# A change to a kernel

A Trainium2 kernel in raw Bass. Each change is traced through the code before it is run; then its result is given, and at the end why.

## The inputs

From the reference program:

~~~python
D_MODEL = 1024
BATCH = 1
SEQ = 512
DEPTH = 1
DEC_BATCH = 1
DEC_SEQ = 64
PAST_LEN = 512
CHUNK = 64
SSM_WIDTH = D_MODEL
SSM_GROUP = 16
SSM_GROUPS = SSM_WIDTH // SSM_GROUP
SSM_STATE = 64
N_HEADS = 16
HEAD_DIM = 64
N_KV_HEADS = 4
Q_PER_KV = N_HEADS // N_KV_HEADS
ATT_WIDTH = N_HEADS * HEAD_DIM
KV_WIDTH = N_KV_HEADS * HEAD_DIM
WINDOW = 128
WIN_CHUNKS = WINDOW // CHUNK
N_MEM = 256
X_HEADS = 4
X_HEAD_DIM = D_MODEL // X_HEADS
X_WIDTH = X_HEADS * X_HEAD_DIM
D_FF = 4 * D_MODEL
EPS = 1e-6
NEG_INF = -1e30
OFF_Q = SSM_WIDTH
OFF_K = OFF_Q + ATT_WIDTH
OFF_V = OFF_K + KV_WIDTH
OFF_GS = OFF_V + KV_WIDTH
OFF_GA = OFF_GS + D_MODEL
IN_WIDTH = OFF_GA + D_MODEL
kernel_name = "hybrid_s5_swa_streaming_step"
~~~

The reference program's inputs, by name, type and shape:

~~~text
x_prompt: float32 [1, 512, 1024]
x_sample: float32 [1, 64, 1024]
mem_prompt: float32 [1, 256, 1024]
cache_win_k: float32 [1, 1, 128, 4, 64]
cache_win_v: float32 [1, 1, 128, 4, 64]
state_ssm_re: float32 [1, 1, 64, 64]
state_ssm_im: float32 [1, 1, 64, 64]
cache_mem_k: float32 [1, 1, 256, 4, 256]
cache_mem_v: float32 [1, 1, 256, 4, 256]
norm_mix_pre: float32 [1, 1024]
norm_mix_post: float32 [1, 1024]
w_in: float32 [1, 1024, 4608]
ssm_a_re: float32 [1, 64, 64]
ssm_a_im: float32 [1, 64, 64]
ssm_log_dt: float32 [1, 64]
ssm_b_re: float32 [1, 64, 64, 16]
ssm_b_im: float32 [1, 64, 64, 16]
ssm_c_re: float32 [1, 64, 16, 64]
ssm_c_im: float32 [1, 64, 16, 64]
ssm_d: float32 [1, 1024]
w_glu: float32 [1, 1024, 1024]
attn_sinks: float32 [1, 16]
p_ssm: float32 [1, 1024, 1024]
p_att: float32 [1, 1024, 1024]
w_out: float32 [1, 1024, 1024]
norm_x_pre: float32 [1, 1024]
norm_x_post: float32 [1, 1024]
norm_mem: float32 [1, 1024]
w_xq: float32 [1, 1024, 1024]
w_xk: float32 [1, 1024, 1024]
w_xv: float32 [1, 1024, 1024]
w_xo: float32 [1, 1024, 1024]
norm_ff_pre: float32 [1, 1024]
norm_ff_post: float32 [1, 1024]
w_ff1: float32 [1, 1024, 4096]
w_ff2: float32 [1, 4096, 1024]
~~~

## The kernel

This version passes the check below. Parts that the changes do not touch are left out, as marked.

~~~python
import math
from contextlib import ExitStack
import concourse.bass as bass
from concourse import mybir
F32 = mybir.dt.float32
F32R = mybir.dt.float32r
I32 = mybir.dt.int32
ACT = mybir.ActivationFunctionType
ALU = mybir.AluOpType
AX = mybir.AxisListType
P = 128
D = 1024
KT = D // P
TP, TS = 512, 64
TT = TP + TS
# ... lines 16 to 21 left out
PAIRS = 32
# ... lines 23 to 30 left out
C3 = TWO_PI - C1 - C2
T_Z, T_PATT, T_GLU, T_PSSM, T_WOUT = 0, 36, 44, 52, 60
T_XK, T_XV, T_XQ, T_XO, T_FF = 68, 76, 84, 92, 100
# ... lines 34 to 39 stand in the diff
            "ssm_d")
class Chain:
    def __init__(self, eng, sem):
        self.eng, self.sem, self.base, self.k, self.i, self.per = eng, sem, 0, 0, None, 0
# ... lines 44 to 54 left out
def build(nc, a):
    ds = bass.ds
    ctx = ExitStack()
    with ctx:
        def at(off, name, shape, dt=F32):
            with ExitStack() as s:
                if off:
                    s.enter_context(nc.sbuf_tensor(f"below_{name}", [P, off // 4], F32))
                return s.enter_context(nc.sbuf_tensor(name, shape, dt))
# ... lines 64 to 77 left out
        fin = at(2528, "fin", [P, 2, PAIRS, 2])
        init = at(3040, "init", [P, 2, PAIRS])
        a4init = at(3296, "a4init", [P, 2, PAIRS])
# ... lines 81 to 104 left out
        Q0 = Z0 + 8 * TT * 4
        q4 = at(Q0, "q4", [P, 4, TT // CH, 2 * CH])
        K0 = Z0 + 16 * TT * 4
        xin = at(Q0, "xin", [P, 5, D])
        xn = at(Z0, "xn", [P, 2, D])
        xsq = [at(X0 + i * 4096, f"xsq{i}", [P, D]) for i in range(4)] + [at(N0, "xsq4", [P, D])]
        craw = at(Q0 + 20480, "craw", [P, 2, 8, HD])
        st5 = at(Q0 + 24576, "st5", [PAIRS, 5, P])
        vecs = at(Q0 + 27136, "vecs", [64, P])
# ... lines 114 to 121 left out
        btab = nxt("btab", [P, 2, 16, PAIRS])
        ctab = nxt("ctab", [P, 2, PAIRS, 16])
        pw = nxt("pw", [P, 2, 5, PAIRS])
# ... lines 125 to 128 left out
        dz = at(off[0], "dz", [P, 32, PAIRS])
# ... lines 130 to 136 left out
        braw = at(off[0], "braw", [PAIRS, 2, P, 16])
# ... lines 138 to 151 left out
        fb = at(N0 + 4 * TT * 4, "fb", [P, 2, SB, PAIRS])
        npwi = at(N0 + 4 * TT * 4 + 1024, "npwi", [P, 5, PAIRS])
        thl = at(N0 + 4 * TT * 4 + 1664, "thl", [P, 3, PAIRS])
# ... lines 155 to 172 left out
        fout = nxt("fout", [PAIRS, 4, P])
# ... lines 174 to 177 left out
        m1 = at(Q0, "m1", [P, KT, TT])
# ... lines 179 to 209 left out
        xT = at(Q0, "xT", [P, 4, D])
# ... lines 211 to 214 left out
        fL = at(A0 + KT * (TT + TS) * 4, "fL", [P, KT, TP], F32R)
        g1 = at(N0, "g1", [P, D])
        g2 = at(N0 + 4096, "g2", [P, D])
# ... lines 218 to 224 stand in the diff
        stmp = at(Z0 + 34816 + 4608, "stmp", [P, 4, HT])
        p_1 = at(N0 + 9216, "p_1", [P, HT])
        p_16 = at(N0 + 10368, "p_16", [P, HT])
# ... lines 228 to 234 left out
        sp_ = ctx.enter_context(nc.psum_tensor("sp", [P, 4, 512], F32))
# ... lines 236 to 253 left out
        def sem(name):
            return ctx.enter_context(nc.semaphore(name))
# ... lines 256 to 262 left out
        w_loaded = [sem(f"w_loaded{s}") for s in range(5)]
# ... lines 264 to 274 left out
        wl_done = sem("wl_done")
        gemm_done = sem("gemm_done")
        evac_act = sem("evac_act")
        evac_dve = sem("evac_dve")
        in_h = sem("in_h")
        in_l = sem("in_l")
# ... lines 281 to 287 stand in the diff
        xh_done = sem("xh_done")
        xl_done = sem("xl_done")
        g_ps = sem("g_ps")
        g_cp = sem("g_cp")
        st_ps = sem("st_ps")
# ... lines 293 to 299 stand in the diff
        xtab_cp = sem("xtab_cp")
        toep_cp = sem("toep_cp")
        u_stored = sem("u_stored")
# ... lines 303 to 305 left out
        y_loaded = sem("y_loaded")
        xm_cp = sem("xm_cp")
# ... lines 308 to 314 stand in the diff
        h_ready = sem("h_ready")
        y_ps = sem("y_ps")
# ... lines 317 to 374 left out
        xnr_ready = sem("xnr_ready")
# ... lines 376 to 378 left out
        th_ready = sem("th_ready")
        yh_ready = sem("yh_ready")
# ... lines 381 to 387 stand in the diff
        kept = sem("kept")
        joined = sem("joined")
# ... lines 390 to 418 left out
        ROW_BANKS = ({0: sp_[:, 0:2], 1: sp_[:, 0:2], "h": sp_[:, 2:4], 2: sp_[:, 0:2], 3: sp_[:, 2:4]},
# ... lines 420 to 422 left out
        def raw_slot(t):
            if t >= T_FF + 16 and (t - T_FF) % 16 < 8:
# ... lines 425 to 435 stand in the diff
            return n + 16 * seven_done(n)
# ... lines 437 to 447 stand in the diff
            return {"RA": (0, 0, 8), "T1": (2, 0, 4), "T3": (2, 4, 8), "T2": (1, 0, 4), "RB1": (3, 0, 4),
                    "T4": (3 if p % 2 else 1, 4, 8)}[name]
        def operand_source(p, name):
            if name == "RA":
# ... lines 452 to 462 stand in the diff
            return out22_done, 4 * (q - 1) + p + 1
        def out_done(g, c, u):
# ... lines 465 to 467 left out
            n = order.index(u)
# ... lines 469 to 488 left out
        ACT_BEFORE = {T_Z: 0, T_PATT: 36, T_GLU: 36, T_PSSM: 44, T_XK: 44, T_XQ: 52}
        DVE_BEFORE = {T_Z: 0, T_PATT: 0, T_GLU: 8, T_PSSM: 8, T_WOUT: 16, T_XK: 16, T_XQ: 16, T_XO: 24, T_FF: 24}
        block = ctx.enter_context(nc.Block())
        @block.sync
        def _(sp):
            def load_w(t, s, src):
                if not isinstance(t, int):
                    sp.wait_ge(wl_done, t - 1)
                elif t >= 2:
                    assert s == raw_slot(t)
                    sp.wait_ge(wl_done, slot_free(t))
                sp.dma_start(wraw[s][:], src).then_inc(w_loaded[s], 16)
            for i, (t0, n) in enumerate(tok):
                src = a["x_prompt"][0, t0:t0 + n, :] if i < 4 else a["x_sample"][0]
                sp.dma_start(xin[0:n, i, :], src).then_inc(x_loaded[i], 16)
# ... lines 504 to 508 left out
            for i, name in enumerate(("ssm_a_re", "ssm_a_im", None, "state_ssm_re", "state_ssm_im")):
                if name:
                    src = a[name][0] if len(a[name].shape) == 3 else a[name][0, 0]
                    sp.dma_start(st5[:, i, :], src.rearrange("(r g) p -> r (g p)", g=2)).then_inc(st5_loaded, 16)
            sp.dma_start(dz[0:PAIRS, 31, 0:2], a["ssm_log_dt"][0].rearrange("(r g) -> r g", g=2)).then_inc(st5_loaded, 16)
# ... lines 514 to 520 left out
            with nc.allow_non_contiguous_dma(reason="16 sinks, once"):
                for j in range(2):
                    for par in range(2):
                        src = a["attn_sinks"][0].rearrange("(r j p) -> j p r", j=2, p=2)[j, par]
                        sp.dma_start(sink[64 * j:64 * j + 64, par::2], src.partition_broadcast(64)).then_inc(sink_loaded, 16)
# ... lines 526 to 540 left out
                            sp.dma_start(z[r:r + 16, m, :].rearrange("k (s c) -> k s c", s=SB),
                                         y_away[m, 64 * jj:64 * jj + 64, (2 * b + g) * NB:(2 * b + g + 1) * NB]
                                         .rearrange("(s k) c -> k s c", k=16)).then_inc(y_loaded, 16)
# ... lines 544 to 550 stand in the diff
                if t >= 19 and (t - 16) % 3 == 0:
                    m = (t - 16) // 3
                    sp.wait_ge(y_ps, m)
# ... lines 554 to 556 left out
            for t0, name in ((T_PATT, "p_att"), (T_GLU, "w_glu"), (T_PSSM, "p_ssm"), (T_WOUT, "w_out"), (T_XK, "w_xk"),
                             (T_XV, "w_xv"), (T_XQ, "w_xq"), (T_XO, "w_xo")):
                for j in range(8):
                    if t0 in (T_WOUT, T_XK, T_XV, T_XO):
                        c, i, w = j // 4, j % 4, raw_slot(t0 + j)
                        if t0 + j == T_XK + 4:
                            sp.wait_ge(gemm_done, T_XK)
                        else:
                            sp.wait_ge(wl_done, slot_free(t0 + j))
                        sp.dma_start(wraw[w][:].rearrange("p (k a) c -> p k (a c)", k=2),
                                     w_of[name][:, 2 * i:2 * i + 2, 512 * c:512 * c + 512]).then_inc(w_loaded[w], 16)
# ... lines 568 to 622 left out
                    if t0 == T_XQ and j == 5:
                        sp.wait_ge(xnr_ready, 5)
                        sp.dma_start(smv[:], a["cache_mem_v"][0, 0].rearrange("(m p) h d -> p m (h d)", p=P)).then_inc(smv_loaded, 16)
            for q in range(QUARTERS):
                for j in range(8):
                    t = T_FF + 16 * q + j
                    src = w_of["w_ff1"][:, :, 1024 * q + j * P:1024 * q + (j + 1) * P]
                    if q == 0:
                        load_w(t, j % 2, src)
# ... lines 632 to 648 stand in the diff
                for j in range(8):
# ... lines 650 to 657 stand in the diff
                        sp.wait_ge(wl_done, operand_at(q, 3, "T4"))
                        sp.dma_start(xT[:], x2_away[:]).then_inc(x2_back, 16)
                    sp.dma_start(wraw[j % 2][:].rearrange("p (k a) c -> p k (a c)", k=2),
                                 w_ff2[:, 8 * q + 2 * i:8 * q + 2 * i + 2, 512 * c:512 * c + 512]).then_inc(w_loaded[j % 2], 16)
# ... lines 662 to 671 left out
        @block.gpsimd
        def _(pool):
# ... lines 674 to 690 left out
            def bk(ap, shape):
                return ap.unsqueeze(len(ap.shape)).broadcast_to(shape)
            def phase_args(m):
                sh = [P, PB, NB]
                th = bk(thl[:, 0, ds(PB * m, PB)], sh)
                tl = bk(thl[:, 1, ds(PB * m, PB)], sh)
                ci = cidx[:].unsqueeze(1).broadcast_to(sh)
# ... lines 698 to 704 left out
                g.tensor_tensor(e0, e0, e1, ALU.add).then_inc(earg_ready, 1)
            def in_table(m):
# ... lines 707 to 709 left out
                for c, (f0, f1, op) in enumerate(((0, 1, ALU.subtract), (1, 0, ALU.add))):
                    for i, (f, b) in enumerate(((f0, 0), (f1, 1))):
                        fa = fb[:, f, :, ds(PB * m, PB)].rearrange("p s j -> p j s").unsqueeze(3).broadcast_to(sh)
                        ba = btab[:, b, :, ds(PB * m, PB)].rearrange("p k j -> p j k").unsqueeze(2).broadcast_to(sh)
# ... lines 714 to 718 left out
            def out_table(m):
# ... lines 720 to 724 left out
                for c, (f0, f1, op) in enumerate(sets):
                    for i, (f, b) in enumerate((f0, f1)):
                        fa = f[:, :, ds(PB * m, PB)].rearrange("p s j -> p j s").unsqueeze(3).broadcast_to(sh)
                        ca = ctab[:, b, ds(PB * m, PB), :].unsqueeze(2).broadcast_to(sh)
# ... lines 729 to 735 left out
            def e_table(m):
                if m >= 2:
                    pool.wait_ge(h_ready, m - 1)
                pool.wait_ge(trig_ready, m + 1)
                e0 = earg[:, 0].rearrange("p (j c) -> p j c", j=PB)
# ... lines 741 to 751 stand in the diff
                    phase_args(m)
                out_table(m)
                e_table(m)
# ... lines 755 to 770 left out
                pool.wait_ge(kx_ready, half + 3)
            for n in range(9):
                pool.wait_ge(rden_ready, n + 1)
# ... lines 774 to 806 stand in the diff
                else:
                    pool.wait_ge(ff2_evac, 37 + u)
                g.tensor_tensor(o_tile(u, c), o_tile(u, 0) if c == 0 else s_tile(u), gff[:, 512 * c:512 * c + 512], ALU.mult) \
# ... lines 810 to 818 left out
        @block.scalar
        def _(act):
            seq = Chain(act, act_seq)
            s_ = nc.scalar
            def split_h(t, j):
                if isinstance(t, int):
                    w = raw_slot(t)
                    act.wait_ge(w_loaded[w], 16 * raw_uses(t))
                else:
                    w = j % 2
                    act.wait_ge(w_loaded[w], 8 * (t - w) + 16)
                if not isinstance(t, int):
                    act.wait_ge(gemm_done, t - 3)
                elif t >= T_FF + 16 and 8 <= (t - T_FF) % 16 < 11:
                    act.wait_ge(gemm_done, product_at((t - T_FF) // 16, 3, ("RA1", "T2", "T3")[(t - T_FF) % 16 - 8]))
                elif t >= 4 and t != T_FF + 2:
# ... lines 835 to 870 left out
            def cut_h(dst, src):
                n_raw[0] += 1
                act.wait_ge(raw_ready, n_raw[0])
                s_.activation(dst, src, ACT.Copy).then_inc(in_h, 1)
            def evac_z(t, j):
# ... lines 876 to 881 left out
                elif t < 2:
# ... lines 883 to 886 left out
                elif t < 8:
                    s_.activation(z[:, t, :].rearrange("p (s h c) -> p h c s", s=SB, h=2),
                                  result(j).rearrange("p h (c s) -> p h c s", s=SB), ACT.Copy).then_inc(evac_act, 1)
# ... lines 890 to 896 stand in the diff
                seq(last)
                last = s_.activation(turns[:], turns[:], ACT.Identity, bias=magic[:, 1:2])
                if m < 2:
                    last.then_inc(turns_ready, 1)
            def products(m):
                act.wait_ge(e_ready, m)
                for i in range(2):
                    for j in range(PB):
                        last = s_.activation(earg[:, i, j * NB:(j + 1) * NB], cidx[:], ACT.Copy,
                                             scale=thl[:, i, PB * m + j:PB * m + j + 1])
                last.then_inc(turns_ready, 1)
            def trig(m):
                act.wait_ge(earg_ready, m + 1)
                if m >= 2:
                    act.wait_ge(h_ready, m - 1)
                for j in range(PB):
                    s_.activation(rho[m % 2][:, j, :], cmask[:], ACT.Copy, scale=thl[:, 2, PB * m + j:PB * m + j + 1])
# ... lines 914 to 917 left out
            for t in range(8):
                split_h(t + AHEAD, t + AHEAD)
                if t == 0:
                    evac_z(0, 0)
                    act.wait_ge(st_ps, 1)
                    s_.activation(dz[:, 0:5, :], sp_[:, 3, 0:160].rearrange("p (i r) -> p i r", i=5), ACT.Copy).then_inc(st_cp, 1)
# ... lines 924 to 926 left out
                if t == 1:
                    act.wait_ge(st_ps, 2)
                    for c in range(2):
                        for q in range(2):
                            src = sp_[0:64, 2 * c + q, :].rearrange("p (r g k) -> p g r k", g=2, k=16)
                            for h in range(2):
                                last = s_.activation(ctab[64 * h:64 * h + 64, c, 16 * q:16 * q + 16, :], src[:, h], ACT.Copy)
                    last.then_inc(st_cp, 1)
                    act.wait_ge(st_cp, 2)
                    s_.activation(dz[:, 5], dz[:, 2], ACT.Exp).then_inc(disc_a, 1)
# ... lines 937 to 943 stand in the diff
                    s_.activation(dz[:, 12], dz[:, 9], ACT.Sin, scale=-0.5, bias=halfpi[:, 0:1]).then_inc(disc_a, 1)
                if t >= 2:
                    evac_z(t, t)
# ... lines 947 to 1056 left out
            s_.activation(fout[:], sp_[0:PAIRS, :, KV + P:512], ACT.Copy).then_inc(va_cp, 1)
# ... lines 1058 to 1148 left out
            def square_out(g, c, u, n):
                act.wait_ge(*out_done(g, c, u))
                src = out_tile(g, c, u)
                done, i = ((ss0_ready, 0), (ss1_ready, 1))[c]
                s_.activation(ndump[g][0:src.shape[0], 0:512], src, ACT.Square, accum_out=stat(i, u)).then_inc(done, 1)
# ... lines 1154 to 1204 left out
            for j in range(16):
# ... lines 1206 to 1208 left out
                if j in (6, 7, 12, 13):
                    key_copy((6, 7, 12, 13).index(j))
# ... lines 1211 to 1213 left out
                if j in (1, 4, 9, 10, 14):
                    n = (1, 4, 9, 10, 14).index(j)
# ... lines 1216 to 1323 left out
                  .then_inc(root5_ready, 1)
            def operand_h(q, p, name):
                if name in ("RA", "RB1"):
# ... lines 1327 to 1333 stand in the diff
                    act.wait_ge(gemm_done, g_count(T_FF + 16 * q))
                elif p:
                    act.wait_ge(gemm_done, product_at(q, p - 1, "RA1" if name == "RA" else name))
                else:
                    act.wait_ge(gemm_done, g_count(T_FF + 16 * q - {"RA": 3, "T2": 2, "T4": 2, "T1": 1, "T3": 1, "RB1": 0}[name]))
                i, k0, k1 = operand_place(p, name)
                s_.activation(wH[i][:, k0:k1, :], operand_source(p, name), ACT.Copy).then_inc(wh_done, 1)
            def keep(q, p, name):
                product, dst, bank, use = {"p1": ("RA0", p_1, 0, "12"), "p16": ("T2", p_16, 0, "11"),
                                           "p5": ("T1", p_5, 2, "21")}[name]
                act.wait_ge(gemm_done, product_at(q, p, product))
                if 4 * q + p > 4:
                    act.wait_ge(joined, join_at(q, p, use)[1] - 3)
                s_.activation(dst[:], PAIR_BANK[p % 2][bank], ACT.Copy).then_inc(kept, 1)
            def out_22(q, p):
                act.wait_ge(gemm_done, product_at(q, p, "T4"))
                s_.activation(raw[:, 0, HT:TT], PAIR_BANK[p % 2][0], ACT.Relu).then_inc(out22_done, 1)
# ... lines 1351 to 1364 left out
            def sum_h(i):
# ... lines 1366 to 1368 left out
                src = (sq, raw, stmp, raw)[i - 1]
                dst = bH[:, 0:4, HT:TT] if i == 1 else sumH[(0, 1, 0, 2)[i - 1]][:]
                s_.activation(dst, four(src), ACT.Copy).then_inc(sumh_done, 1)
            for q in range(QUARTERS):
# ... lines 1373 to 1379 stand in the diff
                    if p:
# ... lines 1381 to 1398 stand in the diff
                    pair_square(q, 3, 1)
                    pair_square(q, 3, 0)
# ... lines 1401 to 1409 left out
                for j in range(8):
                    t = T_FF + 8 + 16 * q + j
# ... lines 1412 to 1418 stand in the diff
                            sum_h(i)
            for u in range(4):
# ... lines 1421 to 1428 left out
        @block.vector
        def _(dve):
            seq = Chain(dve, dve_seq)
            v = nc.vector
            def split_l(t, j):
                w = raw_slot(t) if isinstance(t, int) else j % 2
                dve.wait_ge(wh_done, w_count(t + 1) if isinstance(t, int) else t + 1)
                high, low = halves_of(t, j)
                v.tensor_tensor(low[:], wraw[w][:], high[:], ALU.subtract).then_inc(wl_done, 1)
# ... lines 1438 to 1442 left out
            def cut_l(dst, src, h):
                n_in[0] += 1
                dve.wait_ge(in_h, n_in[0])
                v.tensor_tensor(dst, src, h, ALU.subtract).then_inc(in_l, 1)
# ... lines 1447 to 1483 left out
            row_l(3)
            row_l(4)
# ... lines 1486 to 1492 stand in the diff
            def tt(out, x0, x1, op):
                seq(v.tensor_tensor(out, x0, x1, op))
            for t in range(8):
                split_l(t + AHEAD, t + AHEAD)
                if t == 1:
# ... lines 1498 to 1507 left out
                    v.scalar_tensor_tensor(d(9), d(8), -1.0, d(8), ALU.mult, ALU.max).then_inc(disc_v, 1)
# ... lines 1509 to 1512 left out
                if t == 2:
                    tt_ = v.tensor_scalar(d(17), d(8), 4.0 / TWO_PI, None, ALU.mult)
                    seq(tt_)
                    seq(v.tensor_scalar(d(18), d(17), MAGIC, MAGIC, ALU.add, ALU.subtract))
# ... lines 1517 to 1523 stand in the diff
                    seq(v.tensor_scalar(d(19), d(19), -2.0, 1.0, ALU.mult, ALU.add))
                    tt(d(20), d(11), d(12), ALU.mult)
# ... lines 1526 to 1537 left out
                if t == 4:
# ... lines 1539 to 1555 left out
                    seq(v.tensor_copy(init[:], dz[:, 3:5, :]))
                    tt(d(21), pw[:, 0, 4, :], init[:, 0], ALU.mult)
                    tt(d(22), pw[:, 1, 4, :], init[:, 1], ALU.mult)
                    tt(a4init[:, 0], d(21), d(22), ALU.subtract)
                    tt(d(21), pw[:, 0, 4, :], init[:, 1], ALU.mult)
                    tt(d(22), pw[:, 1, 4, :], init[:, 0], ALU.mult)
                    dve.wait_ge(const_ready, 1)
                    dve.wait_ge(g_cp, 1)
# ... lines 1564 to 1570 stand in the diff
                return ap[:, ds(PB * m, PB)].unsqueeze(2)
            def turn_in(m):
                dve.wait_ge(v_ps, m + 1)
# ... lines 1574 to 1584 left out
                for i, c in ((0, 0), (2, 1)):
                    w = rot[:, i, :, NBP:NBP + 1]
                    last = v.tensor_tensor(w, w, b4(a4init[:, c], m), ALU.add)
                seq(last)
            def scan_and_turn(m):
# ... lines 1590 to 1606 left out
                start = init[:, :, PB * m:PB * m + PB].unsqueeze(3)
# ... lines 1608 to 1615 left out
            def ssm_step(m):
# ... lines 1617 to 1620 left out
                if m == 7:
                    seq(v.tensor_tensor(bias[:], dist[:].unsqueeze(1).broadcast_to([P, 8, 192]),
                                        slope[:].unsqueeze(2).broadcast_to([P, 8, 192]), ALU.mult))
# ... lines 1624 to 1666 left out
            def band_step(n, b):
# ... lines 1668 to 1676 left out
                elif n < 7:
# ... lines 1678 to 1741 left out
            def out_gain(g, c, u):
                if c == 0:
                    dve.wait_ge(ss0_ready, 5 * g + (5 if u == "h" else u + 1))
                else:
                    dve.wait_ge(ss1_ready, 5 * g + ROWS.index(u) + 1)
                src = out_tile(g, c, u)
                v.tensor_tensor(o_row(g, u)[:, 512 * c:512 * c + 512], src, (g1, g3)[g][0:src.shape[0], 512 * c:512 * c + 512], ALU.mult) \
# ... lines 1749 to 1762 left out
            def row_xn(g, u, n):
# ... lines 1764 to 1766 left out
                v.scalar_tensor_tensor(o_row(g, u), x_row(u), stat(7, u), (g2, g4)[g][0:rows], ALU.mult, ALU.mult) \
                 .then_inc(xnr_ready, 1)
# ... lines 1769 to 1801 left out
            for j in range(16):
# ... lines 1803 to 1809 left out
                if j in (2, 5, 10, 11, 14):
                    n = (2, 5, 10, 11, 14).index(j)
# ... lines 1812 to 1836 left out
            def head_norm(h):
                dve.wait_ge(xp_ready, h + 1)
                seq(v.reciprocal(rden[:, h % 2, 0:4], den[:, h % 2, 0:4]))
                v.tensor_tensor(pch[:], pch[:], rden[:, h % 2, 0:4].unsqueeze(2).broadcast_to([P, 4, NMEM]), ALU.mult).then_inc(xn_ready, 1)
            def sample_norm():
                dve.wait_ge(xp_ready, 5)
                seq(v.reciprocal(rden[:, 0, 4:6], den[:, 0, 4:6]))
                v.tensor_tensor(pcs[:], pcs[:], rden[:, 0, 4:6].unsqueeze(2).broadcast_to([P, 2, NMEM]), ALU.mult).then_inc(xn_ready, 1)
# ... lines 1845 to 1949 left out
            def operand_l(q, p, name):
                dve.wait_ge(wh_done, operand_at(q, p, name))
                i, k0, k1 = operand_place(p, name)
                v.tensor_tensor(wL[i][:, k0:k1, :], operand_source(p, name), wH[i][:, k0:k1, :], ALU.subtract).then_inc(wl_done, 1)
# ... lines 1954 to 1958 left out
            def out_12(q, p):
                dve.wait_ge(*kept_at(q, p, "p1"))
                dve.wait_ge(gemm_done, product_at(q, p, "RA1"))
                dve.wait_ge(raw_ready, N_RAW + 8 * q + 2 * p)
                v.tensor_tensor(raw[:, 0, 0:HT], PAIR_BANK[p % 2][1], p_1[:], ALU.add).then_inc(joined, 1)
            def out_21(q, p):
                dve.wait_ge(*kept_at(q, p, "p5"))
                dve.wait_ge(gemm_done, product_at(q, p, "T3"))
                v.tensor_tensor(raw[:, 1, HT:TT], p_5[:], PAIR_BANK[p % 2][0], ALU.subtract).then_inc(joined, 1)
            def out_11(q, p):
                dve.wait_ge(*kept_at(q, p, "p16"))
                dve.wait_ge(gemm_done, product_at(q, p, "RB1"))
                v.tensor_tensor(raw[:, 1, 0:HT], PAIR_BANK[p % 2][2], p_16[:], ALU.subtract).then_inc(joined, 1)
# ... lines 1972 to 2003 left out
                    v.tensor_tensor(sumL[2][:], s3r, sumH[2][:], ALU.subtract).then_inc(suml_done, 1)
            for q in range(QUARTERS):
# ... lines 2006 to 2024 stand in the diff
                        operand_l(q, p + 1, "T3")
                    else:
                        split_l(T_FF + 16 * q + 10, 2)
# ... lines 2028 to 2034 stand in the diff
                for j in range(0 if q else 8):
                    t = T_FF + 16 * q + j
# ... lines 2037 to 2048 left out
                    v.tensor_tensor(fL[:, j, :], sq[:, j % 2, 0:TP], fH[:, j, 0:TP], ALU.subtract).then_inc(in_l, 1)
                for j in range(8):
                    t = T_FF + 8 + 16 * q + j
# ... lines 2052 to 2058 stand in the diff
                    if j == 3 or (j == 7 and q < QUARTERS - 1):
                        for n in range(5):
                            evac_unit(q, j // 4, n)
# ... lines 2062 to 2069 left out
        @block.tensor
        def _(pe):
            mm = nc.tensor.matmul
            tr = nc.tensor.transpose
            def gemm(t, j, xh, xl, free, ready=None, cols=((0, HT), (HT, HT)), middle=None, later=None):
                pe.wait_ge(wl_done, t + 1)
                if free is not None:
                    pe.wait_ge(*free)
# ... lines 2078 to 2103 left out
                    last = mm(gp[:, 2 + t, 0:320], w[:, k, :], y[:, k, 256:TT], start=(n == 0), stop=(n == 3 * KT - 1))
                last.then_inc(gemm_done, 1)
            def turn_vectors():
# ... lines 2107 to 2113 stand in the diff
            def turn_rows(i):
                t0, n = tok[i]
                pe.wait_ge(xnt_ready, i + 1)
# ... lines 2117 to 2133 left out
            first_half(0, (wl_done, 1), wL[0], aH)
# ... lines 2135 to 2139 left out
            first_half(1, (wl_done, 2), wL[1], aH)
# ... lines 2141 to 2146 left out
            def z_slab(t, j, ready=None, middle=None, later=None):
                free = (evac_act, 2 if t == 2 else t - 1)
                gemm(t, j, aH, aL, free, ready, ((0, 256), (256, 320)) if isinstance(t, int) and 8 <= t < 16 else ((0, HT), (HT, HT)), middle, later)
            for t in range(8):
# ... lines 2151 to 2160 left out
                if t == 2:
                    pe.wait_ge(b_loaded, 32)
                    pe.wait_ge(st_cp, 2)
                    for c in range(2):
                        for k in range(16):
                            last = tr(sp_[:, c, k * PAIRS:(k + 1) * PAIRS], braw[:, c, :, k], ident[0:PAIRS, 0:PAIRS])
# ... lines 2167 to 2299 left out
            def last_turns():
# ... lines 2301 to 2308 left out
                for w in range(2):
                    for c in range(2):
                        tr(sp_[0:PAIRS, 2 * w + c, KV + P:512], fin[:, c, :, w], ident[:])
# ... lines 2312 to 2334 left out
            def patt_half(j, h, part=slice(0, 2)):
# ... lines 2336 to 2338 left out
                pe.wait_ge(wl_done, t + 1)
# ... lines 2340 to 2352 left out
            def band_step(n, b, wide, v_wide, v_narrow, scores, meanwhile=None):
# ... lines 2354 to 2377 left out
                for piece in (("wide",) if wide else ()) + ("narrow",):
# ... lines 2379 to 2382 left out
                    for kv in range(4):
                        c = slice(kv * HD, (kv + 1) * HD)
                        for par in range(2):
                            dst = sp_[64 * par:64 * par + 64, 2, kv * P:(kv + 1) * P]
                            st = dict(start=(kv == 0 and (piece == "wide" or not wide)),
# ... lines 2388 to 2415 left out
            for j in range(8):
                free = (evac_dve, 8 + j - 1) if j < 2 else (evac_act, ACT_BEFORE[T_GLU] + j - 1)
                gemm(T_GLU + j, j, bH, bL, free, IN_Y if j == 0 else None)
            for j in range(8):
                free = (evac_act, ACT_BEFORE[T_PSSM] + j - 1) if j < 2 else (evac_dve, 8 + j - 1)
                gemm(T_PSSM + j, j, aH, aL, free, IN_Y2 if j == 0 else None)
# ... lines 2422 to 2438 left out
            def turn_row(g, u, n):
                pe.wait_ge(xnr_ready, 5 * g + n)
# ... lines 2441 to 2447 left out
                bank = ROW_BANKS[g][u]
                for k in range(KT):
                    last = tr(bank[:, k // 4, (k % 4) * P:(k % 4) * P + rows], o_row(g, u)[:, k * P:(k + 1) * P], ident[0:rows, 0:rows])
                last.then_inc(rows_ps, 1)
            for i in range(4):
                pe.wait_ge(wl_done, T_WOUT + i + 1)
# ... lines 2454 to 2466 left out
            for i in range(2):
                pe.wait_ge(wl_done, T_WOUT + 4 + i + 1)
# ... lines 2469 to 2475 left out
            pe.wait_ge(wl_done, T_WOUT + 8)
# ... lines 2477 to 2493 left out
            for j in range(16):
                n, i = j // 4, j % 4
                pe.wait_ge(wl_done, T_XK + j + 1)
# ... lines 2497 to 2510 left out
                if j in (5, 6, 11, 12):
                    key_turn((5, 6, 11, 12).index(j))
                if j in (0, 4, 8, 9, 13):
                    r = (0, 4, 8, 9, 13).index(j)
# ... lines 2515 to 2546 left out
            def head_turn(h):
# ... lines 2548 to 2550 left out
                elif h < 3:
# ... lines 2552 to 2589 left out
            for j in range(8):
                free = (evac_act, ACT_BEFORE[T_XQ] + 2 * (j - 1)) if j < 2 else (evac_dve, DVE_BEFORE[T_XQ] + j - 1)
                gemm(T_XQ + j, j, aH, aL, free)
# ... lines 2593 to 2610 left out
            for i in range(4):
                pe.wait_ge(wl_done, T_XO + i + 1)
# ... lines 2613 to 2620 left out
            for i in range(2):
                pe.wait_ge(wl_done, T_XO + 4 + i + 1)
# ... lines 2623 to 2631 left out
            pe.wait_ge(wl_done, T_XO + 8)
# ... lines 2633 to 2654 left out
            for j in range(4):
                pe.wait_ge(wl_done, T_FF + j + 1)
# ... lines 2657 to 2684 left out
            def begin(j):
                pe.wait_ge(wl_done, T_FF + j + 1)
# ... lines 2687 to 2690 left out
            def pair_products(q, p):
                lower = slice(0, HT)
                upper = slice(HT, TT)
# ... lines 2694 to 2700 stand in the diff
                    if name == "T2":
                        pe.wait_ge(*kept_at(q, p, "p1"))
                    if name == "T3":
                        pe.wait_ge(*kept_at(q, p, "p16"))
                    if name == "RB1":
                        pe.wait_ge(*kept_at(q, p, "p5"))
                    if name == "T4":
                        pe.wait_ge(*join_at(q, p, "21"))
                    i, k0, _ = operand_place(p, operand)
                    k0 += 4 * (name == "RA1")
                    (yH, yL), kk, c = left[name]
                    for k in range(4):
                        for w, y in ((wH[i], yH), (wH[i], yL), (wL[i], yH)):
                            last = mm(bank[name], w[:, k0 + k, :], y[:, kk + k, c],
                                      start=(name in ("RA0", "RA1", "T1") and k == 0 and w is wH[i] and y is yH),
# ... lines 2716 to 2731 left out
            def ff2(q, c):
# ... lines 2733 to 2745 left out
                for i in range(1 if (q, c) == (3, 1) else 4):
                    t = T_FF + 16 * q + 8 + 4 * c + i
                    s = (4 * c + i) % 4
                    pe.wait_ge(wl_done, w_count(t + 1))
# ... lines 2750 to 2759 left out
            def last_units():
                for n, u in enumerate(UNITS):
                    for i in range(1, 4):
                        if n == 0:
                            pe.wait_ge(wl_done, w_count(T_FF + 16 * 3 + 12 + i + 1))
# ... lines 2765 to 2770 left out
            for q in range(QUARTERS):
# ... lines 2772 to 2800 left out
~~~

## The check

Each version is built for the chip and then run in the instruction-level simulator with its race detector on. The run must end, and the outputs must be finite and agree with the reference within bounds. A version can fail by a data race, a semaphore race, a deadlock, NaN or inf, wrong values, a read of memory that it has not written, or a refusal by the build. The simulator fills memory that was never written with NaN and refuses most reads of bytes that still belong to an earlier tile. The race detector takes semaphore waits and drains, with what follows from them, as order. Queue order serves between TensorE's matmuls and transposes, except in the row-tile case below; on another engine it does not order a compute instruction's write after an earlier compute instruction's read, whatever the distance. It also counts as data races, when nothing orders them, two engines on one PSUM bank and 32-partition quadrant, reads included; two matmuls from different row tiles of one tiling mode into one bank and quadrant; and two Pool instructions in which different Q7 cores both read or both write the same 16 partitions, the cores being counted from each operand's start partition. A wait on an engine's compute instruction covers its earlier compute instructions. Most reads of SBUF or PSUM bytes last written under another tensor's name are refused, padding included.

## Change 1, to the kernel above

~~~diff
--- before.py
+++ after.py
@@ -34,6 +34,7 @@
 QUARTERS = 4
 T_END = T_FF + 16 * QUARTERS
 AHEAD = 3
+STEP_READY, PHASE_READY, TURNS_READY, FACTORS_READY = 1, 2, 3, 4
 SSM_SLABS = {m: list(range(12 + 3 * m, 15 + 3 * m)) for m in range(8)}
 G_MIX_PRE, G_MIX_POST, G_X_PRE, G_X_POST, G_MEM, G_FF_PRE, G_FF_POST, G_D = range(8)
 VEC_ROWS = ("norm_mix_pre", "norm_mix_post", "norm_x_pre", "norm_x_post", "norm_mem", "norm_ff_pre", "norm_ff_post",
@@ -218,7 +219,7 @@
         g3 = at(X0, "g3", [P, D])
         g4 = at(X0 + 4096, "g4", [P, D])
         gff = at(S0 + 36864, "gff", [P, D])
-        comb = at(Q0 + 8192, "comb", [P, 4, 4 * P])
+        wsum = at(Q0 + 8192, "wsum", [P, 2, 4 * P])
         s_at = (X0, X0 + 9216, Z0 + 34816)
         sumH = [at(o, f"sumH{i}", [P, 4, HT], F32R) for i, o in enumerate(s_at)]
         sumL = [at(o + 4608, f"sumL{i}", [P, 4, HT], F32R) for i, o in enumerate(s_at)]
@@ -281,7 +282,6 @@
         raw_ready = sem("raw_ready")
         const_ready = sem("const_ready")
         ones_ready = sem("ones_ready")
-        dt_ready = sem("dt_ready")
         xr_ready = sem("xr_ready")
         xnt_ready = sem("xnt_ready")
         xnt_ps = sem("xnt_ps")
@@ -293,7 +293,6 @@
         st_cp = sem("st_cp")
         disc_v = sem("disc_v")
         disc_a = sem("disc_a")
-        coef_ready = sem("coef_ready")
         tab_ready = sem("tab_ready")
         x_tab = sem("x_tab")
         tab_ps = sem("tab_ps")
@@ -308,7 +307,6 @@
         turned_loaded = sem("turned_loaded")
         earg_ready = sem("earg_ready")
         turns_ready = sem("turns_ready")
-        thl_ready = sem("thl_ready")
         trig_ready = sem("trig_ready")
         e_ready = sem("e_ready")
         v_ps = sem("v_ps")
@@ -381,7 +379,8 @@
         unit_ps = sem("unit_ps")
         x2_stored = sem("x2_stored")
         x2_back = sem("x2_back")
-        comb_ready = sem("comb_ready")
+        chain_added = [sem(f"chain_added{i}") for i in range(2)]
+        t3_added = sem("t3_added")
         sum_ready = sem("sum_ready")
         sumh_done = sem("sumh_done")
         suml_done = sem("suml_done")
@@ -425,11 +424,10 @@
                 return t % 2 + 3 * ((t - T_FF) % 4 // 2)
             return (0, 1, 2)[(t - T_XK - 2) % 3] if T_XK + 2 <= t < T_XV + 6 else t % 2
         def raw_uses(t):
-            return sum(raw_slot(i) == raw_slot(t) for i in range(t + 1))
+            return sum(1 + (i >= T_FF + 16 and (i - T_FF) % 16 in (1, 3, 5, 7)) for i in range(t + 1) if raw_slot(i) == raw_slot(t))
         def slot_free(t):
             return w_count(max(i for i in range(t) if raw_slot(i) == raw_slot(t)) + 1)
-        PRODUCTS = ("RA0", "RA1", "T2", "T1", "T3", "RB1", "T4")
-        OPERANDS = ("RA", "T2", "T1", "T3", "RB1", "T4")
+        PRODUCTS = ("RA0", "RA1", "T1", "T2", "T3", "RB1", "T4")
         def seven_done(n):
             return max(0, (n - T_FF - 8) // 16)
         def w_count(n):
@@ -437,11 +435,17 @@
         def g_count(n):
             return n + 20 * seven_done(n)
         def operand_at(q, p, name):
-            return w_count(T_FF + 16 * q) + 6 * p + OPERANDS.index(name) + 1
+            if name == "T4":
+                return w_count(T_FF + 16 * q) + (6 * p + 7 if p < 3 else 24)
+            if p:
+                return w_count(T_FF + 16 * q) + 6 * p + {"RA": 0, "T1": 2, "T3": 3, "RB1": 4, "T2": 5}[name]
+            return w_count(T_FF + 16 * q) + ("RA", "T1", "T3", "T2", "RB1").index(name) + 1
         def product_at(q, p, name):
             return g_count(T_FF + 16 * q) + 7 * p + PRODUCTS.index(name) + 1
-        def comb_at(q, p, name):
-            return 4 * (4 * (q - 1) + p) + ("T3", "T2", "T1", "T4").index(name) + 1
+        def added_at(q, p, name):
+            if name == "T3":
+                return t3_added, 16 * (4 * (q - 1) + p + 1)
+            return chain_added[p % 2], 16 * (3 * (2 * (q - 1) + p // 2) + ("T1", "T2", "T4").index(name) + 1)
         def pair_raw(p):
             return (wraw[3], wraw[4]) if p % 2 else (wraw[0], wraw[1])
         def operand_place(p, name):
@@ -452,11 +456,13 @@
                 return pair_raw(p)[0][:]
             if name == "RB1":
                 return pair_raw(p)[1][:, 4:8, :]
-            return comb[:, ("T1", "T3", "T2", "T4").index(name), :].rearrange("p (k c) -> p k c", k=4)
+            if name == "T3":
+                return pair_raw(p)[1][:, 0:4, :]
+            return wsum[:, p % 2, :].rearrange("p (k c) -> p k c", k=4)
         PAIR_BANK = ((sp_[:, 1, 0:HT], sp_[:, 2, 0:HT], sp_[:, 3, 0:HT]),
                      (gp[:, 1, 0:HT], gp[:, 0, 0:HT], gp[:, 2, 0:HT]))
         def kept_at(q, p, name):
-            return kept, 3 * (4 * (q - 1) + p) + ("p1", "p16", "p5").index(name) + 1
+            return kept, 3 * (4 * (q - 1) + p) + ("p1", "p5", "p16").index(name) + 1
         def join_at(q, p, name):
             return joined, 3 * (4 * (q - 1) + p) + ("12", "21", "11").index(name) + 1
         def last_at(q, p):
@@ -544,7 +550,7 @@
             for t in range(10, 36):
                 load_w(t, t % 2, w_of["w_in"][:, :, t * P:(t + 1) * P])
                 if t == 13:
-                    sp.wait_ge(coef_ready, 1)
+                    sp.wait_ge(disc_v, FACTORS_READY)
                     sp.wait_ge(u_stored, 16 * 8)
                     inputs_by_time(0)
                     inputs_by_time(1)
@@ -632,17 +638,17 @@
                         continue
                     p = j // 2
                     if p >= 2:
-                        sp.wait_ge(wl_done, operand_at(q, p - 2, "RB1"))
-                        sp.wait_ge(comb_ready, comb_at(q, p - 2, "T4"))
+                        sp.wait_ge(wl_done, operand_at(q, p - 2, "T4"))
                     elif p == 0:
                         sp.wait_ge(wl_done, slot_free(t))
-                    elif q == 1:
+                    elif q > 1:
+                        sp.wait_ge(wl_done, operand_at(q - 1, 3, "T4"))
+                    if q == 1 and p < 2:
                         sp.wait_ge(x2_stored, 16)
                         sp.wait_ge(xnr_ready, 10)
-                    else:
-                        sp.wait_ge(wl_done, operand_at(q - 1, 3, "RB1"))
-                        sp.wait_ge(comb_ready, comb_at(q - 1, 3, "T4"))
                     sp.dma_start(pair_raw(p)[j % 2][:], src).then_inc(w_loaded[raw_slot(t)], 16)
+                    if j % 2:
+                        sp.dma_start(operand_source(p, "T1"), src[:, 0:4, :]).then_inc(w_loaded[raw_slot(t)], 16)
                 if q == 0:
                     sp.wait_ge(x2_ready, 10)
                     sp.dma_start(x2_away[:], xT[:]).then_inc(x2_stored, 16)
@@ -650,8 +656,7 @@
                     c, i = j // 4, j % 4
                     t = T_FF + 8 + 16 * q + j
                     if q and j < 2:
-                        sp.wait_ge(wl_done, operand_at(q, 2, "RB1"))
-                        sp.wait_ge(comb_ready, comb_at(q, 2, "T4"))
+                        sp.wait_ge(wl_done, operand_at(q, 2, "T4"))
                     else:
                         sp.wait_ge(wl_done, slot_free(t))
                     if q == QUARTERS - 1 and j == 4:
@@ -741,11 +746,11 @@
                 e1 = earg[:, 1].rearrange("p (j c) -> p j c", j=PB)
                 g.tensor_tensor(ei[m % 2][:], e0, e1, ALU.mult).then_inc(e_ready, 1)
                 pool.wait_ge(e_ready, m + 1)
-            pool.wait_ge(thl_ready, 1)
+            pool.wait_ge(disc_v, TURNS_READY)
             pool.wait_ge(st_cp, 3)
             pool.wait_ge(in_h, KT)
             phase_args(0)
-            pool.wait_ge(coef_ready, 1)
+            pool.wait_ge(disc_v, FACTORS_READY)
             for m in range(PAIRS // PB):
                 in_table(m)
                 if m >= 2:
@@ -774,33 +779,33 @@
                 if n:
                     pool.wait_ge(inv_ps, n)
                 g.tensor_copy(rdenx[:], rden[:, n % 2, :].unsqueeze(2).broadcast_to([P, 8, HD])).then_inc(rdenx_ready, 1)
-            pool.wait_ge(x2_stored, 16)
-            pool.wait_ge(xnr_ready, 10)
-            def combine(q, p):
+            def pair_of(n):
+                return 1 + n // 4, n % 4
+            def first_sums(n):
+                q, p = pair_of(n)
                 ra, rb = pair_raw(p)
                 t = T_FF + 16 * q + 2 * p
-                def free(name):
-                    if p:
-                        pool.wait_ge(wl_done, operand_at(q, p - 1, name))
-                    elif q > 1:
-                        pool.wait_ge(wl_done, operand_at(q - 1, 3, name))
-                def block(name):
-                    return operand_source(p, name)
                 for e in range(2):
                     pool.wait_ge(w_loaded[raw_slot(t + e)], 16 * raw_uses(t + e))
-                free("T3")
-                g.tensor_tensor(block("T3"), rb[:, 4:8, :], rb[:, 0:4, :], ALU.add).then_inc(comb_ready, 1)
-                free("T2")
-                pool.wait_ge(comb_ready, comb_at(q, p, "T3"))
-                g.tensor_tensor(block("T2"), block("T3"), ra[:, 0:4, :], ALU.add).then_inc(comb_ready, 1)
-                free("T1")
-                g.tensor_tensor(block("T1"), rb[:, 0:4, :], ra[:, 0:4, :], ALU.add).then_inc(comb_ready, 1)
-                free("T4")
-                pool.wait_ge(comb_ready, comb_at(q, p, "T2"))
-                g.tensor_tensor(block("T4"), block("T2"), ra[:, 4:8, :], ALU.add).then_inc(comb_ready, 1)
-            for q in range(1, QUARTERS):
-                for p in range(4):
-                    combine(q, p)
+                g.dma_start(operand_source(p, "T1"), ra[:, 0:4, :], accum_op=ALU.add).then_inc(chain_added[p % 2], 16)
+                if n:
+                    pool.wait_ge(*added_at(*pair_of(n - 1), "T3"))
+                g.dma_start(operand_source(p, "T3"), rb[:, 4:8, :], accum_op=ALU.add).then_inc(t3_added, 16)
+            def second_sum(n):
+                q, p = pair_of(n)
+                pool.wait_ge(wl_done, operand_at(q, p, "T1"))
+                g.dma_start(operand_source(p, "T2"), pair_raw(p)[1][:, 4:8, :], accum_op=ALU.add).then_inc(chain_added[p % 2], 16)
+            def third_sum(n):
+                q, p = pair_of(n)
+                pool.wait_ge(wl_done, operand_at(q, p, "T2"))
+                g.dma_start(operand_source(p, "T4"), pair_raw(p)[0][:, 4:8, :], accum_op=ALU.add).then_inc(chain_added[p % 2], 16)
+            for n in range(13):
+                if n < 12:
+                    first_sums(n)
+                if n:
+                    third_sum(n - 1)
+                if n < 12:
+                    second_sum(n)
             def gain(u, c):
                 if c == 0:
                     pool.wait_ge(ssq_ready, u + 1)
@@ -890,7 +895,7 @@
                 else:
                     s_.activation(halves(z[:, t, :]), result(j), ACT.Copy).then_inc(evac_act, 1)
             def whole_turns(m):
-                act.wait_ge(earg_ready, m) if m else act.wait_ge(thl_ready, 1)
+                act.wait_ge(earg_ready, m) if m else act.wait_ge(disc_v, TURNS_READY)
                 for j in range(PB):
                     last = s_.activation(turns[:, j, :], cidx[:], ACT.Identity, bias=magic[:, 0:1],
                                          scale=thl[:, 0, PB * m + j:PB * m + j + 1])
@@ -937,7 +942,7 @@
                 if t == 2:
                     act.wait_ge(st_ps, 3)
                     s_.activation(btab[:].rearrange("p c k r -> p c (k r)"), sp_[:, 0:2, :], ACT.Copy).then_inc(st_cp, 1)
-                    act.wait_ge(disc_v, 1)
+                    act.wait_ge(disc_v, PHASE_READY)
                     s_.activation(dz[:, 10], dz[:, 6], ACT.Exp)
                     s_.activation(thl[:, 2], dz[:, 6], ACT.Exp, scale=4.0)
                     s_.activation(dz[:, 11], dz[:, 8], ACT.Sin, scale=0.5)
@@ -1327,7 +1332,7 @@
                     t = T_FF + 16 * q + 2 * p + (name == "RB1")
                     act.wait_ge(w_loaded[raw_slot(t)], 16 * raw_uses(t))
                 else:
-                    act.wait_ge(comb_ready, comb_at(q, p, name))
+                    act.wait_ge(*added_at(q, p, name))
                 if name == "T4" and p >= 2:
                     act.wait_ge(gemm_done, product_at(q, p - 2, "T4"))
                 elif name == "T4" and p == 1:
@@ -1373,7 +1378,6 @@
                 for p in range(4 if q else 0):
                     if p == 0:
                         operand_h(q, 0, "RB1")
-                        operand_h(q, 0, "T4")
                     else:
                         pair_square(q, p - 1, 1)
                     keep(q, p, "p1")
@@ -1381,18 +1385,18 @@
                         pair_square(q, p - 1, 0)
                     if p < 3:
                         operand_h(q, p + 1, "RA")
-                    else:
+                    operand_h(q, p, "T4")
+                    if p == 3:
                         split_h(T_FF + 16 * q + 8, 0)
+                    keep(q, p, "p5")
+                    if p < 3:
+                        operand_h(q, p + 1, "T1")
                     keep(q, p, "p16")
                     if p < 3:
-                        operand_h(q, p + 1, "T2")
+                        for name in ("T3", "RB1", "T2"):
+                            operand_h(q, p + 1, name)
                     else:
                         split_h(T_FF + 16 * q + 9, 1)
-                    keep(q, p, "p5")
-                    if p < 3:
-                        for name in ("T1", "T3", "RB1", "T4"):
-                            operand_h(q, p + 1, name)
-                    else:
                         split_h(T_FF + 16 * q + 10, 2)
                     out_22(q, p)
                 if q:
@@ -1412,7 +1416,7 @@
                     if j + AHEAD < 8:
                         split_h(t + AHEAD, j + AHEAD)
                     elif j == 7 and q < QUARTERS - 1:
-                        for name in OPERANDS[0:4]:
+                        for name in ("RA", "T1", "T3", "T2"):
                             operand_h(q + 1, 0, name)
                     if q == 0 and j in (2, 3, 5):
                         for i in {2: (1, 2), 3: (3,), 5: (4,)}[j]:
@@ -1486,7 +1490,7 @@
             n_in[0] = KT
             dve.wait_ge(st5_loaded, 80)
             v.tensor_copy(st5[:, 2, :].rearrange("r (g p) -> r g p", g=2),
-                          dz[0:PAIRS, 31, 0:2].unsqueeze(2).broadcast_to([PAIRS, 2, 64])).then_inc(dt_ready, 1)
+                          dz[0:PAIRS, 31, 0:2].unsqueeze(2).broadcast_to([PAIRS, 2, 64])).then_inc(disc_v, 1)
             split_l(2, 2)
             def d(i):
                 return dz[:, i]
@@ -1517,7 +1521,7 @@
                     tt(d(17), d(17), d(18), ALU.subtract)
                     seq(v.tensor_scalar(d(18), d(17), 2.0 ** 15, MAGIC, ALU.mult, ALU.add))
                     seq(v.tensor_scalar(thl[:, 0], d(18), MAGIC, 2.0 ** -15, ALU.subtract, ALU.mult))
-                    v.tensor_tensor(thl[:, 1], d(17), thl[:, 0], ALU.subtract).then_inc(thl_ready, 1)
+                    v.tensor_tensor(thl[:, 1], d(17), thl[:, 0], ALU.subtract).then_inc(disc_v, 1)
                 if t == 3:
                     dve.wait_ge(disc_a, 2)
                     tt(d(19), d(11), d(11), ALU.mult)
@@ -1564,7 +1568,7 @@
                     seq(v.reduce_sum(d(26)[:, 0:16], ident[:].rearrange("p (w k) -> p k w", k=16), axis=AX.X))
                     seq(v.tensor_tensor(dmat[:], gains[:, 8 * G_D:8 * G_D + 8].unsqueeze(2).broadcast_to([P, 8, 16]),
                                         d(26)[:, 0:16].unsqueeze(1).broadcast_to([P, 8, 16]), ALU.mult))
-                    v.tensor_tensor(a4init[:, 1], d(21), d(22), ALU.add).then_inc(coef_ready, 1)
+                    v.tensor_tensor(a4init[:, 1], d(21), d(22), ALU.add).then_inc(disc_v, 1)
                     dve.wait_ge(st_ps, 3)
                     v.memset(hs[:, :, :, 0:1], 0.0).then_inc(y_evac, 1)
             def b4(ap, m):
@@ -2006,19 +2010,17 @@
                 for p in range(4 if q else 0):
                     if p == 0:
                         operand_l(q, 0, "RB1")
-                        operand_l(q, 0, "T4")
                     else:
                         pair_low(q, p - 1, 1)
                         pair_low(q, p - 1, 0)
                     if p < 3:
                         operand_l(q, p + 1, "RA")
+                    out_12(q, p)
+                    operand_l(q, p, "T4")
+                    if p < 3:
+                        operand_l(q, p + 1, "T1")
                     else:
                         split_l(T_FF + 16 * q + 8, 0)
-                    out_12(q, p)
-                    if p < 3:
-                        operand_l(q, p + 1, "T2")
-                        operand_l(q, p + 1, "T1")
-                    else:
                         split_l(T_FF + 16 * q + 9, 1)
                     out_21(q, p)
                     if p < 3:
@@ -2028,7 +2030,7 @@
                     out_11(q, p)
                     if p < 3:
                         operand_l(q, p + 1, "RB1")
-                        operand_l(q, p + 1, "T4")
+                        operand_l(q, p + 1, "T2")
                 if q:
                     pair_low(q, 3, 1)
                     pair_low(q, 3, 0)
@@ -2052,7 +2054,7 @@
                     if j + AHEAD < 8:
                         split_l(t + AHEAD, j + AHEAD)
                     elif j == 7 and q < QUARTERS - 1:
-                        for name in OPERANDS[0:4]:
+                        for name in ("RA", "T1", "T3", "T2"):
                             operand_l(q + 1, 0, name)
                     if q == 0 and j in (0, 1, 2, 4, 5, 6):
                         form_sums(j)
@@ -2107,7 +2109,7 @@
                 pe.wait_ge(vecs_loaded, 128)
                 tr(sp_[:, 2, 0:64], vecs[:], ident[0:64, 0:64]).then_inc(g_ps, 1)
                 pe.wait_ge(st5_loaded, 80)
-                pe.wait_ge(dt_ready, 1)
+                pe.wait_ge(disc_v, STEP_READY)
                 for i in range(5):
                     last = tr(sp_[:, 3, i * PAIRS:(i + 1) * PAIRS], st5[:, i, :], ident[0:PAIRS, 0:PAIRS])
                 last.then_inc(st_ps, 1)
@@ -2694,7 +2696,7 @@
                 left = {"RA0": ((bH, bL), 0, lower), "RA1": ((bH, bL), 4, lower), "T4": ((bH, bL), 4, upper),
                         "T1": ((bH, bL), 0, upper), "T2": ((sumH[0], sumL[0]), 0, lower), "T3": ((sumH[1], sumL[1]), 0, lower),
                         "RB1": ((sumH[2], sumL[2]), 0, lower)}
-                bank = dict(zip(PRODUCTS, (PAIR_BANK[p % 2][i] for i in (0, 1, 0, 2, 0, 2, 0))))
+                bank = dict(zip(PRODUCTS, (PAIR_BANK[p % 2][i] for i in (0, 1, 2, 0, 0, 2, 0))))
                 for name in PRODUCTS:
                     operand = {"RA0": "RA", "RA1": "RA"}.get(name, name)
                     pe.wait_ge(wl_done, operand_at(q, p, operand))
~~~

### Trace

1. The diff in order.
- Constants STEP_READY to FACTORS_READY are 1 to 4.
- `comb` (4 blocks) becomes `wsum` (2 blocks) at Q0 + 8192.
- `dt_ready`, `coef_ready`, `thl_ready` fold into `disc_v`. `comb_ready` gives way to `chain_added[0..1]` and `t3_added`.
- `raw_uses` counts 2 for odd up slabs with q ≥ 1. `PRODUCTS`, `operand_at`, `added_at`, `operand_source` and `kept_at` are renumbered.
- SP: the reload waits change, and each odd slab gets a second DMA into `wsum`.
- Pool: `combine` becomes accumulating DMAs, `first_sums`, `second_sum` and `third_sum`, run over n = 0..12.
- ACT and DVE: operand and keep order changes. PE: T1 goes before T2, and the bank tuple changes.

2. Does the merged `disc_v` still name the right events? All its printed increments are on DVE, in order: dt copy 1, `d(9)` 2, `thl[:, 1]` at t == 2 gives 3, `a4init[:, 1]` at t == 4 gives 4. PE waits 1, ACT 2 (formerly 1), Pool and ACT 3, SP and Pool 4. The numbers match one for one.

3. Load counts. With T_FF = 100, q = 1, slabs 116, 117, 118, 119 go to slots 0, 1, 3, 4. Slab 117 posts 16 for `wraw[1]` and 16 for `wsum`; `raw_uses(117)` adds 2. Could a partial sum of the two meet the wait? The wait asks for the total of both, and earlier totals were consumed before the reload, so no. The same holds for 119, 121 and 123.

4. Operand numbering for q = 1: `w_count(116)` = 116.
- p = 0: RA 117, T1 118, T3 119, T2 120, RB1 121. Then RA(1) 122, T4(0) 123, T1(1) 124, T3(1) 125, RB1(1) 126, T2(1) 127, RA(2) 128, T4(1) 129.
- p = 3: RA 134, T1 136, T3 137, RB1 138, T2 139, T4 140.
ACT issues RB1(0), keep p1, RA(1), T4(0), keep p5, T1(1), keep p16, T3, RB1, T2. DVE issues the same operand sequence. After T4(3) come the splits of slabs 124, 125, 126, counts 141, 142, 143. Formulas and issue order agree.

5. Values of the in-place sums. `wsum` starts as rb low; adding ra low gives T1, adding rb high gives T2, adding ra high gives T4. rb low plus rb high gives T3 in place. These equal the old `combine` values. The Trainium skill's DMA page warns that an accumulate loses updates beside another access of the same bytes. T1's seed is covered by the `w_loaded` total. T2 is issued after `wl_done` at T1, which follows ACT's wait on T1's full `chain_added` count; T4 likewise follows T2. That page also makes accumulate GpSimd-only, and these are on `g`. Closed.

6. Is memory under `wsum` free? It lies inside `xT` (Q0 to Q0 + 16384). For q = 1 and p < 2, SP waits `x2_stored` 16 and `xnr_ready` 10 first. Later pairs wait T4 of p - 2, or of the previous quarter. The raw pair's readers include the T4 DMA, whose completion ACT needs before `wl_done` T4. Those waits order both reuses.

7. PSUM. Bank 0 takes RA0, T2, T3, T4; bank 1 RA1; bank 2 T1, RB1. T2 waits keep p1, RB1 keep p5, T3 keep p16, T4 join "21". `kept_at` order p1, p5, p16 is ACT's order. Moving T1 ahead puts PE in bank 2 while ACT reads bank 0, so no bank is shared. T1 of pair p overwrites what `out_11` of p - 2 read: T4 of p - 1 waited join "21" of p - 1, which DVE issues after that `out_11`. Closed.

8. Pool order inside q = 1. n = 0: `first_sums(0)`, `second_sum(0)` (waits 118). n = 1: `first_sums(1)`, `third_sum(0)` (waits 120), `second_sum(1)` (waits 124). Can `first_sums(1)` block `third_sum(0)`? Its loads need only `x2_stored` and `xnr_ready`, so no. n = 2: `first_sums(2)` needs slabs 120 and 121, loaded after wl_done 123 = T4(0), whose DMA went out at n = 1. Fine; then `third_sum(1)`. n = 3: slabs 122 and 123 need 129 = T4(1), issued at n = 2. Fine; `third_sum(2)` and `second_sum(3)` follow.

9. n = 4 crosses the quarter. Pool first runs `first_sums(4)`, that is q = 2, p = 0, t = 132. Its line `pool.wait_ge(w_loaded[raw_slot(t + e)], 16 * raw_uses(t + e))` needs slab 132 in slot 0. Only after it does Pool reach `third_sum(3)`, the T4 sum for q = 1, p = 3. What does the load of slab 132 need? SP issues it after the q = 1 down loads 124 to 131, and then through `elif p == 0: sp.wait_ge(wl_done, slot_free(t))`. The last slot-0 user before 132 is slab 130, so `slot_free(132)` = `w_count(131)` = 131 + 16 = 147.

10. Can `wl_done` reach 147 without `third_sum(3)`? DVE's increment 140 is `operand_l(1, 3, "T4")`, waiting on `wh_done`. ACT's `operand_h(1, 3, "T4")` waits `added_at(1, 3, "T4")`: `chain_added[1]` at 16 * (3 * 1 + 2 + 1) = 96. Pairs 1 and 3 give six increments on that semaphore, and the sixth is `third_sum(3)`. Without it ACT stops before `split_h(124)` and `wl_done` stays at 139. SP gets stuck even earlier: down slab 126 in slot 0 needs `slot_free(126)` = `w_count(125)` = 141. Slab 132 is never issued.

11. Could another line break the circle? `w_loaded[0]` cannot reach 16 * `raw_uses(132)` from other loads, because that total counts slabs 126, 128, 130 and 132, all behind SP's wait. `third_sum` is called only in the n loop. The cycle is Pool waits slab 132, SP waits wl_done 141, DVE waits ACT's T4 high half, ACT waits `chain_added[1]` 96, whose DMA is behind Pool's wait. No timing enters.

12. Weighing: the counts, values, banks and overlays close on quoted waits. The quarter boundary is a certain cycle on every schedule, met at the last pair of q = 1, before any output of the last quarters. No race or bad value was found ahead of it. The forecast is that the run stops there with all these engines waiting.

Verdict before the run: it deadlocks (chance of passing: 3 in 100).

### Result

The version deadlocked.

~~~text
DeadlockException: Deadlock detected!
simulate(): machine quiescent with 32 timeline(s) still parked — deadlock:
  core 0 I-12059: parked on SemWait { wait: SyncWait { sync_type: semaphore, id: 243, ant_name: Some("kept"), wait_mode: sem_ge_imm, wait_value: Some(12), wait_reg: None }, receive_overhead_ns: 29 }
  core 0 I-2785: parked on SemWait { wait: SyncWait { sync_type: semaphore, id: 238, ant_name: Some("chain_added1"), wait_mode: sem_ge_imm, wait_value: Some(96), wait_reg: None }, receive_overhead_ns: 4 }
  core 0 I-4917: parked on SemWait { wait: SyncWait { sync_type: semaphore, id: 129, ant_name: Some("wh_done"), wait_mode: sem_ge_imm, wait_value: Some(140), wait_reg: None }, receive_overhead_ns: 7 }
~~~

## Trying a fix

Steps 9 to 11 found this circle. The printed parks match: ACT at `chain_added1` 96, DVE at `wh_done` 140, and likely PE at `kept` 12, the "p16" copy of q = 1, p = 3. `third_sum(n - 1)` must precede `first_sums(n)`.

~~~diff
--- before.py
+++ after.py
@@ -801,8 +801,8 @@
                 g.dma_start(operand_source(p, "T4"), pair_raw(p)[0][:, 4:8, :], accum_op=ALU.add).then_inc(chain_added[p % 2], 16)
             for n in range(13):
+                if n:
+                    third_sum(n - 1)
                 if n < 12:
                     first_sums(n)
-                if n:
-                    third_sum(n - 1)
                 if n < 12:
                     second_sum(n)
~~~

`third_sum(n - 1)` waits only for T2 of its own pair, whose sums Pool has already issued, so it no longer depends on slab 132 or 148. Counts on `chain_added` and `t3_added` stay the same, and loads, reuse and banks keep their waits. What remains is a hidden fault in the later quarters, in left-out lines, or in the accumulating DMAs. None shows in the printed code. Chance of passing: 85 in 100.

The patched version passed the check.

The run confirms the reordered loop through all three quarters; the patched version was not run on a chip. The patch cures the circle, but adds more order than needed. Only n = 4 and n = 8 required the swap. At the nine other crossings the next pair's T1 and T3 sums now also stand behind the `wl_done` wait for T2 of the pair before.

## Why change 1 failed

The deciding rule comes from the code: Pool's waits stand in program order, so a wait there must not need a load that depends on work still behind it in the same queue.

Before the change, `combine(q, p)` issued a pair's four sums, T4 included, before Pool waited for any slab of the next pair, so a quarter's last T4 sum could not be left behind.

A chip would be harmed too, since these waits are in the program and no increment can meet them.

The trace in hindsight. The forecast was right. Steps 9 and 10 hold and decide the case: they found the quarter boundary and closed the cycle with the right counts. Step 8 tested the order only inside quarter 1, where it holds, though its "need only" leaves out that slabs 118 and 119 also stand behind the `slot_free` waits of slabs 116 and 117 in SP's queue. Step 6 is inexact for pair 0 of a later quarter: SP waits there on `slot_free`, whose count lies above that of the previous quarter's last T4, so its conclusion stands. Step 2 rested on the printed `disc_v` increments only, with lines between them left out. The patched version keeps the merged `disc_v`, the doubled `raw_uses`, the in-place sums and the bank order, so its pass settles the doubts of steps 2 to 7 for the checker; on a chip they are not run.

To carry over. When compute is turned into a software-pipelined queue whose trips cross an outer loop's boundary, check at that boundary whether the next item's load wait depends on the previous item's last stage, still queued behind it. Work out the wait values there, not only inside one quarter.
